# A change to a kernel

A Trainium2 kernel in Tile. Each change is traced through the code before it is run; then its result is given, and at the end why.

## The inputs

From the reference program:

~~~python
D_MODEL = 1024
BATCH = 1
SEQ = 1024
DEPTH = 1
D_MIX = D_MODEL
D_A = D_MIX // 2
D_B = D_MIX - D_A
N_HEADS_A = 4
HEAD_DIM_A = D_A // N_HEADS_A
CHUNK = 128
N_GROUPS_B = 4
GROUP_DIM_B = D_B // N_GROUPS_B
D_IN = 3 * D_A + 2 * D_B
EPS = 1e-6
kernel_name = "hybrid_gmlp_fnet_encoder_layer"
_first_inputs = setup_inputs
_narrow_inputs = setup_inputs
_drawn_inputs = setup_inputs
def setup_inputs(seed: int = 0) -> dict:
    key = jax.random.key(seed)
    ks = jax.random.split(key, 16)
    f32 = jnp.float32
    x = jax.random.normal(ks[0], (BATCH, SEQ, D_MODEL), f32)
    pre_g = 1.0 + 0.02 * jax.random.normal(ks[1], (DEPTH, D_MODEL), f32)
    post_g = 1.0 + 0.02 * jax.random.normal(ks[2], (DEPTH, D_MODEL), f32)
    w_in = jax.random.normal(ks[3], (DEPTH, D_MODEL, D_IN), f32) * D_MODEL ** -0.5
    ln_g = 1.0 + 0.02 * jax.random.normal(ks[4], (DEPTH, D_A), f32)
    ln_b = 0.02 * jax.random.normal(ks[5], (DEPTH, D_A), f32)
    w_s = jax.random.normal(ks[6], (DEPTH, N_HEADS_A, CHUNK, CHUNK), f32) * CHUNK ** -0.5
    b_s = 0.02 * jax.random.normal(ks[7], (DEPTH, N_HEADS_A, CHUNK), f32)
    w_f = jax.random.normal(ks[8], (DEPTH, N_GROUPS_B, GROUP_DIM_B, GROUP_DIM_B), f32) * GROUP_DIM_B ** -0.5
    b_f = 0.02 * jax.random.normal(ks[9], (DEPTH, N_GROUPS_B, GROUP_DIM_B), f32)
    w_out = jax.random.normal(ks[10], (DEPTH, D_MIX, D_MODEL), f32) * D_MIX ** -0.5
    return {"x": x, "pre_g": pre_g, "post_g": post_g, "w_in": w_in,
            "ln_g": ln_g, "ln_b": ln_b, "w_s": w_s, "b_s": b_s,
            "w_f": w_f, "b_f": b_f, "w_out": w_out}
def setup_inputs(seed=0):
    import zlib
    import numpy as np
    out = dict(_first_inputs(seed))
    spreads = {}
    factors = {}
    for name, (base, spread) in spreads.items():
        noise = np.random.default_rng([zlib.crc32(name.encode()), seed]).standard_normal(out[name].shape)
        drawn = base * np.exp(spread * noise) if base else spread * noise
        out[name] = __import__('jax').numpy.asarray(drawn.astype(out[name].dtype))
    for name, factor in factors.items():
        out[name] = (out[name] * factor).astype(out[name].dtype)
    return out
def setup_inputs(seed=0):
    out = dict(_narrow_inputs(seed))
    wider = {'post_g': 4.42, 'ln_g': 7.21, 'ln_b': 6.11, 'b_s': 6.78, 'b_f': 4.28}
    for name, times in wider.items():
        mean = out[name].mean()
        out[name] = (mean + times * (out[name] - mean)).astype(out[name].dtype)
    return out
def setup_inputs(seed=0):
    import zlib
    import numpy as np
    out = dict(_drawn_inputs(seed))
    spreads = {}
    factors = {}
    for name, (base, spread) in spreads.items():
        noise = np.random.default_rng([zlib.crc32(name.encode()), seed]).standard_normal(out[name].shape)
        drawn = base * np.exp(spread * noise) if base else spread * noise
        out[name] = __import__('jax').numpy.asarray(drawn.astype(out[name].dtype))
    for name, factor in factors.items():
        out[name] = (out[name] * factor).astype(out[name].dtype)
    return out
~~~

## The kernel

This version passes the check below.

~~~python
from contextlib import ExitStack
import concourse.bass as bass
import concourse.tile as tile
from concourse import mybir
from concourse.masks import make_identity
from concourse._compat import with_exitstack
F32 = mybir.dt.float32
F32R = mybir.dt.float32r
AF = mybir.ActivationFunctionType
ALU = mybir.AluOpType
PE = mybir.EngineType.PE
P = 128
S = 1024
D = 1024
KT = D // P
EPS = 1e-6
WARM = 9
RSQRT2 = 0.7071067811865476
@with_exitstack
def encoder_layer_kernel(
    ctx: ExitStack,
    tc: tile.TileContext,
    xT: bass.AP,
    x: bass.AP,
    w_nat: bass.AP,
    w_fea: bass.AP,
    w_out: bass.AP,
    w_sT: bass.AP,
    w_f: bass.AP,
    vec: bass.AP,
    b_s: bass.AP,
    post_g: bass.AP,
    dft: bass.AP,
    out: bass.AP,
):
    nc = tc.nc
    big = ctx.enter_context(tc.tile_pool(name="big", bufs=1))
    con = ctx.enter_context(tc.tile_pool(name="con", bufs=1))
    sm = ctx.enter_context(tc.tile_pool(name="sm", bufs=4))
    ps = ctx.enter_context(tc.tile_pool(name="ps", bufs=8, space=bass.MemoryType.PSUM))
    NS = 40
    def slot(name, shape=(P, 1024), dt=F32):
        return big.tile(list(shape), dt, tag="S", name=name, bufs=NS)
    def raw_slot(name):
        return big.tile([P, 1024], F32, tag="raw", name=name, bufs=4)
    def bank(name):
        return ps.tile([P, 512], F32, tag="ps", name=name)
    def split(src, hi, lo, hi_on_act=True):
        if hi_on_act:
            nc.scalar.copy(hi, src)
        else:
            nc.vector.tensor_copy(hi, src)
        nc.vector.tensor_tensor(lo, src, hi.bitcast(F32), op=ALU.subtract)
    def mm3(o, lh, ll, rh, rl, start, stop):
        nc.tensor.matmul(o, lh, rh, start=start, stop=False)
        nc.tensor.matmul(o, lh, rl, start=False, stop=False)
        nc.tensor.matmul(o, ll, rh, start=False, stop=stop)
    xr0 = raw_slot("xr0")
    wv0 = raw_slot("wv0")
    vec_sb = con.tile([P, 20], F32, name="vec_sb")
    nc.sync.dma_start(xr0[:, 0:512], xT[0, :, 0:512])
    nc.sync.dma_start(wv0[:, 0:512], w_nat[1, 0])
    nc.gpsimd.dma_start(vec_sb, vec)
    nc.sync.dma_start(xr0[:, 512:1024], xT[0, :, 512:1024])
    pre_g, ln_g, b_f, ln_b = (vec_sb[:, a:b] for a, b in ((0, 8), (8, 12), (12, 16), (16, 20)))
    ones = con.tile([P, P], F32, name="ones")
    nc.vector.memset(ones, 1.0)
    ones_r = con.tile([P, P], F32R, name="ones_r")
    nc.scalar.copy(ones_r, ones)
    expo = con.tile([P, 8], F32, name="expo")
    nc.gpsimd.memset(expo, -0.5)
    eps = con.tile([P, 1], F32, name="eps")
    nc.gpsimd.memset(eps, EPS)
    ident = con.tile([P, P], F32, name="ident")
    make_identity(nc, ident)
    def rsqrt(dst, src):
        nc.gpsimd.tensor_tensor(dst, src, expo[:, 0:src.shape[1]], op=ALU.pow)
    pe_order = tc.manual_schedule(engines={PE})
    ctx.enter_context(pe_order)
    warm = bank("warm")
    for i in range(WARM):
        nc.tensor.matmul(warm[:, 0:P], ones, ones, start=True, stop=True)
    halves = [slice(0, 512), slice(512, 1024)]
    hh, hl, wv = [], [], []
    sq = slot("sq")
    for kt in range(KT):
        if kt == 0:
            xr = xr0
        else:
            xr = raw_slot(f"xr{kt}")
            nc.sync.dma_start(xr, xT[kt])
        if kt % 2 == 0:
            wr = wv0 if kt == 0 else raw_slot(f"wv{kt}")
            wv.append((slot(f"wvh{kt}", (P, 2, 512), F32R), slot(f"wvl{kt}", (P, 2, 512), F32R)))
        wrv = wr.rearrange("p (k n) -> p k n", k=2)[:, kt % 2]
        wh, wl = (t[:, kt % 2] for t in wv[-1])
        if kt > 0:
            nc.sync.dma_start(wrv, w_nat[1, kt])
        h = slot(f"hh{kt}", dt=F32R)
        l = slot(f"hl{kt}", dt=F32R)
        hh.append(h)
        hl.append(l)
        if kt == 0:
            split(wrv, wh, wl, hi_on_act=False)
        for sl in (halves if kt == 0 else [slice(0, 1024)]):
            nc.scalar.activation(h[:, sl], xr[:, sl], AF.Copy, scale=pre_g[:, kt:kt + 1])
            nc.vector.scalar_tensor_tensor(l[:, sl], xr[:, sl], pre_g[:, kt:kt + 1], h[:, sl].bitcast(F32), op0=ALU.mult, op1=ALU.subtract)
        if kt > 0:
            split(wrv, wh, wl)
        if kt == 0:
            nc.scalar.activation(sq, xr, AF.Square)
        else:
            sq1 = slot(f"sq{kt}")
            nc.scalar.activation(sq1, xr, AF.Square)
            nc.vector.tensor_tensor(sq, sq, sq1, op=ALU.add)
    sqh = slot("sqh", dt=F32R)
    sql = slot("sql", dt=F32R)
    split(sq, sqh, sql)
    def tok(t, t1):
        return t[:, t1::8]
    def chunk(t, c):
        return t[:, c * P:(c + 1) * P]
    def row_sum(o, hi, lo, sl):
        nc.tensor.matmul(o, ones_r, hi[:, sl], start=True, stop=False)
        nc.tensor.matmul(o, ones_r, lo[:, sl], start=False, stop=True)
    rcol = con.tile([P, 16], F32, name="rcol")
    msq = con.tile([P, 8], F32, name="msq")
    R = con.tile([P, S], F32, name="R")
    Rq = slot("Rq")
    def stat_rows(i):
        prow = bank(f"prow{i}")
        row_sum(prow, sqh, sql, halves[i])
        nc.scalar.copy(Rq[:, halves[i]], prow)
    def diagonal(o, t, scale):
        nc.vector.scalar_tensor_tensor(sm.tile([P, P], F32, name="junk", bufs=2), t, scale, ident, op0=ALU.mult, op1=ALU.mult, accum_out=o)
    def stat_finish():
        for i in range(8):
            diagonal(msq[:, i:i + 1], chunk(Rq, i), 1.0 / D)
        nc.vector.tensor_scalar_add(msq, msq, EPS)
        rsqrt(rcol[:, 0:8], msq)
    def rstd_row():
        nc.scalar.activation(R, Rq, AF.Sqrt, bias=eps, scale=1.0 / D)
        nc.vector.reciprocal(R, R)
        t = slot("newton")
        nc.vector.tensor_tensor(t, R, R, op=ALU.mult)
        nc.vector.scalar_tensor_tensor(t, Rq, D * EPS, t, op0=ALU.add, op1=ALU.mult)
        nc.vector.tensor_scalar(t, t, -0.5 / D, 1.5, op0=ALU.mult, op1=ALU.add)
        nc.vector.tensor_tensor(R, R, t, op=ALU.mult)
        for i in range(8):
            diagonal(rcol[:, 8 + i:9 + i], tok(R, i), 1.0)
    v = []
    def v_finish(c, pv):
        if c % 2 == 0:
            v.append(slot(f"v{c}", (P, 2, 512)))
        vt = v[-1][:, c % 2]
        nc.scalar.activation(vt, pv, AF.Gelu, scale=rcol[:, c:c + 1])
        st = sm.tile([P, 6], F32, name="st")
        nc.vector.bn_stats(st, vt)
        mv = sm.tile([P, 2], F32, name="mv")
        nc.vector.bn_aggr(mv, st)
        ve = sm.tile([P, 1], F32, name="ve")
        nc.vector.tensor_scalar_add(ve, mv[:, 1:2], EPS)
        rs = sm.tile([P, 1], F32, name="rs")
        rsqrt(rs, ve)
        nc.vector.tensor_scalar(vt, vt, mv[:, 0:1], rs, op0=ALU.subtract, op1=ALU.mult)
    def v_step(pv, c, kt):
        wh, wl = (t[:, kt % 2] for t in wv[kt // 2])
        mm3(pv, chunk(hh[kt], c), chunk(hl[kt], c), wh, wl, kt == 0, kt == KT - 1)
    def load_pair(src, name):
        wr = raw_slot(f"{name}r")
        nc.sync.dma_start(wr.rearrange("p (k n) -> p k n", k=2), src.rearrange("k p n -> p k n"))
        wh = slot(f"{name}h", (P, 2, 512), F32R)
        wl = slot(f"{name}l", (P, 2, 512), F32R)
        split(wr.rearrange("p (k n) -> p k n", k=2), wh, wl)
        return wh, wl
    ws_sb = con.tile([P, 512], F32, name="ws_sb")
    Tb = con.tile([P, 512], F32, name="Tb")
    cs_sb = con.tile([P, 2, P], F32, name="cs_sb")
    wf_sb = con.tile([P, 512], F32, name="wf_sb")
    def const_load():
        nc.sync.dma_start(ws_sb, w_sT)
        nc.sync.dma_start(Tb, b_s.broadcast_to([P, 512]))
        nc.sync.dma_start(cs_sb, dft[:, 1040:1296].rearrange("p (a b) -> p a b", a=2))
        nc.sync.dma_start(wf_sb, w_f)
    pvs = [bank(f"pv{c}") for c in range(7)]
    for cs in (range(4), range(4, 7)):
        for term in range(3):
            for c in cs:
                nc.tensor.matmul(pvs[c], chunk((hl if term == 2 else hh)[0], c), wv[0][term == 1][:, 0], start=term == 0, stop=False)
    for kt in range(1, KT):
        for c in range(7):
            v_step(pvs[c], c, kt)
            if kt == KT - 1:
                v_finish(c, pvs[c])
            if kt == 5 and c in (3, 6):
                stat_rows(c // 6)
        if kt == 5:
            stat_finish()
            wz = [load_pair(w_nat[0, 2 * i:2 * i + 2], f"wz{i}") for i in range(4)]
            const_load()
            rstd_row()
    pv = bank("pv7")
    for kt in range(KT):
        v_step(pv, 7, kt)
    v_finish(7, pv)
    def feature_load(f):
        wr = raw_slot(f"wf{f}r")
        nc.sync.dma_start(wr, w_fea[f])
        wh = slot(f"wf{f}h", dt=F32R)
        wl = slot(f"wf{f}l", dt=F32R)
        split(wr, wh, wl)
        return wh, wl
    wq = [feature_load(f) for f in range(2)]
    dft_sb = slot("dft_sb", (P, 1040))
    nc.sync.dma_start(dft_sb, dft[:, 0:1040])
    z = []
    def z_block(t1):
        pz = bank(f"pz{t1}")
        for kt in range(KT):
            wh, wl = (t[:, kt % 2] for t in wz[kt // 2])
            mm3(pz, tok(hh[kt], t1), tok(hl[kt], t1), wh, wl, kt == 0, kt == KT - 1)
        if t1 % 2 == 0:
            z.append(slot(f"z{t1}", (P, 2, 512)))
        nc.scalar.activation(z[-1][:, t1 % 2], pz, AF.Copy, scale=rcol[:, 8 + t1:9 + t1])
    Z = []
    def dft_group(g):
        H = slot(f"H{g}", (P, 8, 130))
        for j in range(4):
            ph = bank(f"ph{g}{j}")
            for i, t1 in enumerate((j, j + 4)):
                nc.tensor.matmul(ph[:, i * 130:(i + 1) * 130], z[t1 // 2][:, t1 % 2, g * P:(g + 1) * P], dft_sb[:, t1 * 130:(t1 + 1) * 130], start=i == 0, stop=i == 1, skip_group_check=True)
            nc.scalar.copy(H[:, j::4, :], ph[:, 0:260].rearrange("p (i n) -> p i n", i=2))
        T = slot(f"T{g}", (P, 8, 130))
        nc.vector.tensor_tensor(T[:, 4:8], H[:, 0:4], H[:, 4:8], op=ALU.add)
        nc.vector.tensor_tensor(H[:, 4:8], H[:, 0:4], H[:, 4:8], op=ALU.subtract)
        nc.vector.tensor_tensor(T[:, 0:2], T[:, 4:6], T[:, 6:8], op=ALU.add)
        nc.vector.tensor_tensor(T[:, 2:4], T[:, 4:6], T[:, 6:8], op=ALU.subtract)
        Zg = slot(f"Z{g}", (P, 2, 8, 65))
        def ri(t):
            return t.rearrange("p (r k) -> p r k", r=2)
        def zz(a, b):
            if a <= b:
                flat = Zg.rearrange("p r k n -> p (r k) n")
                return flat[:, a:a + 8 + (b - a) + 1:8 + (b - a), :]
            flat = Zg.rearrange("p r k n -> p (r k) n")
            return flat[:, a:b + 8 + 1:8 + b - a, :]
        def tt(o, a, b, op):
            nc.vector.tensor_tensor(o, a, b, op=op)
        c0, d0, c1, d1 = (ri(T[:, i]) for i in range(4))
        b0, b1, b2, b3 = (ri(H[:, 4 + i]) for i in range(4))
        p_, m_, ep, em = (ri(T[:, 4 + i]) for i in range(4))
        tt(zz(0, 0), c0, d0, ALU.add)
        tt(zz(4, 4), c0, d0, ALU.subtract)
        tt(zz(2, 6), c1, d1[:, ::-1], ALU.add)
        tt(zz(6, 2), c1, d1[:, ::-1], ALU.subtract)
        tt(p_, b1, b3, ALU.add)
        tt(m_, b1, b3, ALU.subtract)
        tt(ep, b0, b2[:, ::-1], ALU.add)
        tt(em, b0, b2[:, ::-1], ALU.subtract)
        np_, nm = c0, c1
        tt(np_, m_, p_[:, ::-1], ALU.add)
        tt(nm, m_, p_[:, ::-1], ALU.subtract)
        def stt(o, n, c, e):
            nc.vector.scalar_tensor_tensor(o, n, c, e, op0=ALU.mult, op1=ALU.add)
        stt(zz(1, 7), np_, RSQRT2, ep)
        stt(zz(5, 3), np_, -RSQRT2, ep)
        stt(zz(7, 1), nm, RSQRT2, em)
        stt(zz(3, 5), nm, -RSQRT2, em)
        Z.append(Zg)
    cw = {}
    def channel_dft():
        cwh = slot("cwh", (P, 2, 512), F32R)
        cwl = slot("cwl", (P, 2, 512), F32R)
        for i in range(2):
            pc = bank(f"pc{i}")
            mm3(pc, csh[:, i], csl[:, i], wfh, wfl, True, True)
            split(pc, cwh[:, i], cwl[:, i])
            cw[i] = (cwh[:, i], cwl[:, i])
    def gate_bias():
        pt = bank("pt")
        row_sum(pt, wss[:, 0], wss[:, 1], slice(0, 512))
        for hd in range(4):
            sl = slice(hd * P, (hd + 1) * P)
            nc.vector.scalar_tensor_tensor(Tb[:, sl], pt[:, sl], ln_b[:, hd:hd + 1], Tb[:, sl], op0=ALU.mult, op1=ALU.add)
    wss = slot("wss", (P, 2, 512), F32R)
    split(ws_sb, wss[:, 0], wss[:, 1])
    for t1 in range(8):
        z_block(t1)
        if t1 == 4:
            gate_bias()
    def feature_tile(f, epilogue, between=None):
        wh, wl = wq[f]
        for half, sl in enumerate(halves):
            pf = bank(f"pf{f}{half}")
            for kt in range(KT):
                ks = slice(kt * P, (kt + 1) * P)
                mm3(pf, wh[:, ks], wl[:, ks], hh[kt][:, sl], hl[kt][:, sl], kt == 0, kt == KT - 1)
            if between and half == 0:
                between()
            epilogue(half, sl, pf)
        if f + 2 < 12:
            wq.append(feature_load(f + 2))
    Bf = []
    def fourier_group(g):
        Bg = slot(f"B{g}", (P, 8, P))
        Bf.append(Bg)
        gs = slice(g * P, (g + 1) * P)
        zs = Z[g]
        for half in range(2):
            pp = bank(f"pp{g}{half}")
            pq = bank(f"pq{g}{half}")
            for o, r in ((pp, 0), (pq, 1)):
                zh, zl = (t[:, r, half * 4:half * 4 + 4, :] for t in zs)
                mm3(o[:, 0:260], cw[r][0][:, gs], cw[r][1][:, gs], zh, zl, True, True)
            pb = sm.tile([P, 4, 65], F32, name="pb", bufs=2)
            nc.scalar.activation(pb.rearrange("p k n -> p (k n)"), pp[:, 0:260], AF.Identity, bias=b_f[:, g:g + 1])
            qv = pq[:, 0:260].rearrange("p (k n) -> p k n", k=4)
            nc.vector.tensor_tensor(Bg[:, half * 4:half * 4 + 4, 0:65], pb, qv, op=ALU.add)
            lo = 4 - half * 4
            rev = Bg[:, lo:lo + 4, 127:64:-1][:, ::-1, :]
            nc.vector.tensor_tensor(rev, pb[:, :, 1:64], qv[:, :, 1:64], op=ALU.subtract)
    A = {}
    def gate_head(hd):
        A[hd] = slot(f"A{hd}")
        hs = slice(hd * P, (hd + 1) * P)
        tb = Tb[:, hs].unsqueeze(1).broadcast_to([P, 4, P])
        for half, sl in enumerate(halves):
            pg = bank(f"pg{hd}{half}")
            for i in range(4):
                c = half * 4 + i
                nc.tensor.matmul(pg[:, i * P:(i + 1) * P], v[c // 2][:, c % 2, hs], ws_sb[:, hs], start=i == 0, stop=i == 3, skip_group_check=True)
            nc.vector.scalar_tensor_tensor(A[hd][:, sl].rearrange("p (c n) -> p c n", c=4), pg.rearrange("p (c n) -> p c n", c=4), ln_g[:, hd:hd + 1], tb, op0=ALU.mult, op1=ALU.add)
    mh, ml = [], []
    def scaled(pf, sl, func):
        t = sm.tile([P, 512], F32, name="t", bufs=4)
        nc.vector.tensor_tensor(t, pf, R[:, sl], op=ALU.mult)
        nc.scalar.activation(t, t, func)
        return t
    def u_epilogue(f):
        def run(half, sl, pf):
            t = scaled(pf, sl, AF.Gelu)
            nc.vector.tensor_tensor(A[f][:, sl], A[f][:, sl], t, op=ALU.mult)
        return run
    def g_epilogue(f, src):
        m0 = slot(f"mh{f}", dt=F32R)
        m1 = slot(f"ml{f}", dt=F32R)
        mh.append(m0)
        ml.append(m1)
        def run(half, sl, pf):
            t = scaled(pf, sl, AF.Silu)
            nc.vector.tensor_tensor(t, t, src[:, sl], op=ALU.mult)
            split(t, m0[:, sl], m1[:, sl])
        return run
    for f in range(4):
        feature_tile(f, u_epilogue(f), lambda: gate_head(f))
        dft_group(f)
        if f == 1:
            wfs = slot("wfs", (P, 2, 512), F32R)
            css = slot("css", (P, 2, 2, P), F32R)
            wfh, wfl, csh, csl = wfs[:, 0], wfs[:, 1], css[:, 0], css[:, 1]
            split(wf_sb, wfh, wfl)
            split(cs_sb, csh, csl)
    channel_dft()
    for f in range(4, 8):
        zs = slot(f"Zh{f - 4}", (P, 2, 8, 65), F32R), slot(f"Zl{f - 4}", (P, 2, 8, 65), F32R)
        split(Z[f - 4], *zs)
        Z[f - 4] = zs
        feature_tile(f, g_epilogue(f - 4, A[f - 4]))
        fourier_group(f - 4)
    woh, wol = [[], []], [[], []]
    def out_load(half, i):
        wr = raw_slot(f"wo{half}{i}")
        wrv = wr.rearrange("p (k n) -> p k n", k=2)
        nc.sync.dma_start(wrv, w_out[2 * i:2 * i + 2, :, half * 512:(half + 1) * 512].rearrange("k p n -> p k n"))
        wh = slot(f"wo{half}{i}h", (P, 2, 512), F32R)
        wl = slot(f"wo{half}{i}l", (P, 2, 512), F32R)
        split(wrv, wh, wl)
        woh[half].append(wh)
        wol[half].append(wl)
    for f in range(8, 12):
        feature_tile(f, g_epilogue(f - 4, Bf[f - 8].rearrange("p k n -> p (k n)")))
        out_load(0, f - 8)
    for i in range(4):
        out_load(1, i)
    pg_sb = slot("pg_sb")
    nc.sync.dma_start(pg_sb, post_g.broadcast_to([P, D]))
    nc.vector.tensor_scalar_mul(pg_sb, pg_sb, float(D) ** 0.5)
    x_t = x.rearrange("(c p) d -> c p d", c=8)
    out_t = out.rearrange("(c p) d -> c p d", c=8)
    xin, yt, ssq = {}, {}, {}
    def x_load(i):
        xin[i] = raw_slot(f"x{i}")
        nc.sync.dma_start(xin[i], x_t[i])
    def y_part(i, j, lo, hi):
        w = hi - lo
        half, a = lo // 512, lo % 512
        py = bank(f"py{i}{j}")[:, 0:w]
        ss = slice(i * P, (i + 1) * P)
        for e in range(8):
            mm3(py, mh[e][:, ss], ml[e][:, ss], woh[half][e // 2][:, e % 2, a:a + w], wol[half][e // 2][:, e % 2, a:a + w], e == 0, e == 7)
        if j == 0:
            ssq[i] = sm.tile([P, 4], F32, name="ssq")
            yt[i] = slot(f"y{i}")
        jk = sm.tile([P, 512], F32, name="jk", bufs=2)
        nc.scalar.activation(jk[:, 0:w], py, AF.Square, accum_out=ssq[i][:, j:j + 1])
        return py
    def y_scale(i, py, lo, hi):
        nc.vector.tensor_tensor(yt[i][:, lo:hi], py, pg_sb[:, lo:hi], op=ALU.mult)
    def y_tile(i, parts, outs):
        n = len(parts)
        part = sm.tile([P, 1], F32, name="part")
        rs = sm.tile([P, 1], F32, name="rsy")
        for j, (lo, hi) in enumerate(parts):
            py = y_part(i, j, lo, hi)
            if j < n - 1:
                y_scale(i, py, lo, hi)
                prev = D * EPS if j == 0 else part
                nc.vector.tensor_scalar_add(part, ssq[i][:, j:j + 1], prev)
            yield
        nc.vector.tensor_tensor(part, ssq[i][:, n - 1:n], part, op=ALU.add)
        rsqrt(rs, part)
        y_scale(i, py, lo, hi)
        for lo, hi in outs:
            nc.vector.scalar_tensor_tensor(yt[i][:, lo:hi], yt[i][:, lo:hi], rs, xin[i][:, lo:hi], op0=ALU.mult, op1=ALU.add)
            nc.sync.dma_start(out_t[i][:, lo:hi], yt[i][:, lo:hi])
        yield
    parts = [(0, 512), (512, 1024)]
    for i in range(3):
        x_load(i)
    first = [y_tile(i, parts, [(0, D)]) for i in range(2)]
    for _ in range(3):
        for g in first:
            next(g)
    for i in range(2, 8):
        if i > 2:
            x_load(i)
        last = i == 7
        for _ in y_tile(i, [(0, 512), (512, 768), (768, 1024)] if last else parts, [(0, 384), (384, 768), (768, 1024)] if last else [(0, D)]):
            pass
def _dft_consts():
    import numpy as np
    t2, t1, k2 = np.arange(128)[:, None, None], np.arange(8)[None, :, None], np.arange(65)[None, None, :]
    a = 2 * np.pi * ((k2 * (8 * t2 + t1)) % 1024) / 1024
    m = np.stack([np.cos(a), -np.sin(a)], axis=2).reshape(128, 1040)
    c = np.arange(128)
    b = 2 * np.pi * ((c[:, None] * c[None, :]) % 128) / 128
    n = 1.0 / np.sqrt(1024.0 * 128.0)
    return np.concatenate([m, n * np.cos(b), n * np.sin(b)], axis=1).astype(np.float32)
def kernel(**inputs):
    import numpy as np
    import concourse.bacc as _bacc
    from concourse.bass_utils import run_bass_kernel_spmd as _run
    a = {k: np.asarray(v) for k, v in inputs.items()}
    x = a["x"][0]
    w = a["w_in"][0]
    u, v, ga, z, gb = (w[:, i * 512:(i + 1) * 512] for i in range(5))
    fea = np.concatenate([u, ga, gb], axis=1).reshape(8, 128, 12, 128).transpose(2, 1, 0, 3).reshape(12, 128, 1024)
    arrays = {
        "xT": x.T.reshape(8, 128, 1024),
        "x": x,
        "w_nat": np.stack([z.reshape(8, 128, 512), v.reshape(8, 128, 512)]),
        "w_fea": fea,
        "w_out": a["w_out"][0].reshape(8, 128, 1024),
        "w_sT": a["w_s"][0].transpose(2, 0, 1).reshape(128, 512),
        "w_f": a["w_f"][0].transpose(1, 0, 2).reshape(128, 512),
        "vec": np.concatenate([a["pre_g"].reshape(8, 128).T, a["ln_g"].reshape(4, 128).T, a["b_f"].reshape(4, 128).T, a["ln_b"].reshape(4, 128).T], axis=1),
        "b_s": a["b_s"].reshape(1, 512),
        "post_g": a["post_g"].reshape(1, 1024),
        "dft": _dft_consts(),
    }
    arrays = {f"in_{k}": np.ascontiguousarray(v) for k, v in arrays.items()}
    nc = _bacc.Bacc("TRN2", target_bir_lowering=False, num_devices=1)
    args = {k[3:]: nc.dram_tensor(k, v.shape, mybir.dt.from_np(v.dtype), kind="ExternalInput").ap() for k, v in arrays.items()}
    args["out"] = nc.dram_tensor("out_0", (S, D), F32, kind="ExternalOutput").ap()
    with tile.TileContext(nc) as tc:
        encoder_layer_kernel(tc, **args)
    r = _run(nc, [arrays], core_ids=[0])
    return r.results[0]["out_0"].reshape(1, S, D)
~~~

## The check

Each version is built for the chip and then run in the instruction-level simulator with its race detector on. The run must end, and the outputs must be finite and agree with the reference within bounds. A version can fail by a data race, a semaphore race, a deadlock, NaN or inf, wrong values, a read of memory that it has not written, or a refusal by the build. The simulator fills memory that was never written with NaN and refuses most reads of bytes that still belong to an earlier tile. Tile gives a tile its slot at its first write; tiles of one tag take their slots in the order in which the code first writes them, while other ready work may be reordered; a deadlock over slots is found when the kernel is built. The race detector takes semaphore waits and drains, with what follows from them, as order. Queue order serves between TensorE's matmuls and transposes, except in the row-tile case below; on another engine it does not order a compute instruction's write after an earlier compute instruction's read, whatever the distance. It also counts as data races, when nothing orders them, two engines on one PSUM bank and 32-partition quadrant, reads included; two matmuls from different row tiles of one tiling mode into one bank and quadrant; and two Pool instructions in which different Q7 cores both read or both write the same 16 partitions, the cores being counted from each operand's start partition. A wait on an engine's compute instruction covers its earlier compute instructions. Most reads of SBUF or PSUM bytes last written under another tensor's name are refused, padding included.

## Change 1, to the kernel above

~~~diff
--- before.py
+++ after.py
@@ -38,9 +38,11 @@
     con = ctx.enter_context(tc.tile_pool(name="con", bufs=1))
     sm = ctx.enter_context(tc.tile_pool(name="sm", bufs=4))
     ps = ctx.enter_context(tc.tile_pool(name="ps", bufs=8, space=bass.MemoryType.PSUM))
-    NS = 40
+    NS = 36
     def slot(name, shape=(P, 1024), dt=F32):
         return big.tile(list(shape), dt, tag="S", name=name, bufs=NS)
+    def tmp(name, shape=(P, 1024), dt=F32):
+        return big.tile(list(shape), dt, tag="tmp", name=name, bufs=4)
     def raw_slot(name):
         return big.tile([P, 1024], F32, tag="raw", name=name, bufs=4)
     def bank(name):
@@ -82,7 +84,7 @@
         nc.tensor.matmul(warm[:, 0:P], ones, ones, start=True, stop=True)
     halves = [slice(0, 512), slice(512, 1024)]
     hh, hl, wv = [], [], []
-    sq = slot("sq")
+    sq = tmp("sq")
     for kt in range(KT):
         if kt == 0:
             xr = xr0
@@ -110,11 +112,11 @@
         if kt == 0:
             nc.scalar.activation(sq, xr, AF.Square)
         else:
-            sq1 = slot(f"sq{kt}")
+            sq1 = tmp(f"sq{kt}")
             nc.scalar.activation(sq1, xr, AF.Square)
             nc.vector.tensor_tensor(sq, sq, sq1, op=ALU.add)
-    sqh = slot("sqh", dt=F32R)
-    sql = slot("sql", dt=F32R)
+    sqh = tmp("sqh", dt=F32R)
+    sql = tmp("sql", dt=F32R)
     split(sq, sqh, sql)
     def tok(t, t1):
         return t[:, t1::8]
@@ -126,7 +128,7 @@
     rcol = con.tile([P, 16], F32, name="rcol")
     msq = con.tile([P, 8], F32, name="msq")
     R = con.tile([P, S], F32, name="R")
-    Rq = slot("Rq")
+    Rq = tmp("Rq")
     def stat_rows(i):
         prow = bank(f"prow{i}")
         row_sum(prow, sqh, sql, halves[i])
@@ -141,7 +143,7 @@
     def rstd_row():
         nc.scalar.activation(R, Rq, AF.Sqrt, bias=eps, scale=1.0 / D)
         nc.vector.reciprocal(R, R)
-        t = slot("newton")
+        t = tmp("newton")
         nc.vector.tensor_tensor(t, R, R, op=ALU.mult)
         nc.vector.scalar_tensor_tensor(t, Rq, D * EPS, t, op0=ALU.add, op1=ALU.mult)
         nc.vector.tensor_scalar(t, t, -0.5 / D, 1.5, op0=ALU.mult, op1=ALU.add)
@@ -210,27 +212,34 @@
         wl = slot(f"wf{f}l", dt=F32R)
         split(wr, wh, wl)
         return wh, wl
-    wq = [feature_load(f) for f in range(2)]
-    dft_sb = slot("dft_sb", (P, 1040))
-    nc.sync.dma_start(dft_sb, dft[:, 0:1040])
     z = []
+    def z_gather(t1):
+        g = tmp(f"zgh{t1}", (P, KT, P), F32R), tmp(f"zgl{t1}", (P, KT, P), F32R)
+        for kt in range(KT):
+            for o, h in zip(g, (hh[kt], hl[kt])):
+                nc.vector.tensor_copy(o[:, kt], tok(h.bitcast(F32), t1))
+        return g
+    zg = {0: z_gather(0)}
     def z_block(t1):
+        if t1 < 7:
+            zg[t1 + 1] = z_gather(t1 + 1)
+        gh, gl = zg[t1]
         pz = bank(f"pz{t1}")
         for kt in range(KT):
             wh, wl = (t[:, kt % 2] for t in wz[kt // 2])
-            mm3(pz, tok(hh[kt], t1), tok(hl[kt], t1), wh, wl, kt == 0, kt == KT - 1)
+            mm3(pz, gh[:, kt], gl[:, kt], wh, wl, kt == 0, kt == KT - 1)
         if t1 % 2 == 0:
             z.append(slot(f"z{t1}", (P, 2, 512)))
         nc.scalar.activation(z[-1][:, t1 % 2], pz, AF.Copy, scale=rcol[:, 8 + t1:9 + t1])
     Z = []
     def dft_group(g):
-        H = slot(f"H{g}", (P, 8, 130))
+        H = tmp(f"H{g}", (P, 8, 130))
         for j in range(4):
             ph = bank(f"ph{g}{j}")
             for i, t1 in enumerate((j, j + 4)):
                 nc.tensor.matmul(ph[:, i * 130:(i + 1) * 130], z[t1 // 2][:, t1 % 2, g * P:(g + 1) * P], dft_sb[:, t1 * 130:(t1 + 1) * 130], start=i == 0, stop=i == 1, skip_group_check=True)
             nc.scalar.copy(H[:, j::4, :], ph[:, 0:260].rearrange("p (i n) -> p i n", i=2))
-        T = slot(f"T{g}", (P, 8, 130))
+        T = tmp(f"T{g}", (P, 8, 130))
         nc.vector.tensor_tensor(T[:, 4:8], H[:, 0:4], H[:, 4:8], op=ALU.add)
         nc.vector.tensor_tensor(H[:, 4:8], H[:, 0:4], H[:, 4:8], op=ALU.subtract)
         nc.vector.tensor_tensor(T[:, 0:2], T[:, 4:6], T[:, 6:8], op=ALU.add)
@@ -286,8 +295,13 @@
     split(ws_sb, wss[:, 0], wss[:, 1])
     for t1 in range(8):
         z_block(t1)
-        if t1 == 4:
+        if t1 == 1:
             gate_bias()
+            wq = [feature_load(0)]
+        elif t1 == 5:
+            wq.append(feature_load(1))
+    dft_sb = tmp("dft_sb", (P, 1040))
+    nc.sync.dma_start(dft_sb, dft[:, 0:1040])
     def feature_tile(f, epilogue, between=None):
         wh, wl = wq[f]
         for half, sl in enumerate(halves):
@@ -362,7 +376,7 @@
             split(cs_sb, csh, csl)
     channel_dft()
     for f in range(4, 8):
-        zs = slot(f"Zh{f - 4}", (P, 2, 8, 65), F32R), slot(f"Zl{f - 4}", (P, 2, 8, 65), F32R)
+        zs = tmp(f"Zh{f - 4}", (P, 2, 8, 65), F32R), tmp(f"Zl{f - 4}", (P, 2, 8, 65), F32R)
         split(Z[f - 4], *zs)
         Z[f - 4] = zs
         feature_tile(f, g_epilogue(f - 4, A[f - 4]))
@@ -382,7 +396,7 @@
         out_load(0, f - 8)
     for i in range(4):
         out_load(1, i)
-    pg_sb = slot("pg_sb")
+    pg_sb = tmp("pg_sb")
     nc.sync.dma_start(pg_sb, post_g.broadcast_to([P, D]))
     nc.vector.tensor_scalar_mul(pg_sb, pg_sb, float(D) ** 0.5)
     x_t = x.rearrange("(c p) d -> c p d", c=8)
@@ -400,7 +414,7 @@
             mm3(py, mh[e][:, ss], ml[e][:, ss], woh[half][e // 2][:, e % 2, a:a + w], wol[half][e // 2][:, e % 2, a:a + w], e == 0, e == 7)
         if j == 0:
             ssq[i] = sm.tile([P, 4], F32, name="ssq")
-            yt[i] = slot(f"y{i}")
+            yt[i] = tmp(f"y{i}")
         jk = sm.tile([P, 512], F32, name="jk", bufs=2)
         nc.scalar.activation(jk[:, 0:w], py, AF.Square, accum_out=ssq[i][:, j:j + 1])
         return py
~~~

### Trace

**1. Hunks, in order.**
- `NS = 36` cuts tag "S" by four slots; `tmp` adds tag "tmp" with `bufs=4`.
- `sq`, `sq1..7`, `sqh`, `sql`, `Rq` and `newton` move to "tmp".
- `z_gather` is new. It copies strided token columns of `hh`/`hl` into contiguous F32R tiles by VectorE, and `z_block` uses those as stationary operands.
- `wq` loads move into the z loop at t1 = 1 and 5; `gate_bias` moves from t1 = 4 to t1 = 1; the `dft_sb` load moves after the loop, into "tmp".
- `H`, `T`, `Zh`, `Zl`, `pg_sb` and `y` move to "tmp".

**2. Space.** The largest S tile is still `Zg`, 2·8·65·4 = 4160 B. The largest tmp tile is `dft_sb`/`H`/`T`/`Zh`, 1040·4 = 4160 B. 36 + 4 slots of equal size equal the former 40, so the pool "big" does not grow.

**3. tmp, statistics phase.** `sq` holds one slot and sq1..3 take the rest. `sq4` waits for `sq1`, whose last reader is the add into `sq`. `sqh` and `sql` take slots of sq4 and sq5, or whichever finish, all read by adds written earlier. `Rq` can take the slot of `sq` or `sq7`; `sq` ends at the split. `newton` then sits beside `Rq`, `sqh`, `sql`. No tile here waits for a later one.

**4. tmp, gathers.** `zgh0`/`zgl0` follow `newton` and may need the `sqh`/`sql` slots, whose last readers are the `row_sum` matmuls at kt = 5, earlier in the PE order. `z_block(0)` first writes gather 1, which needs `Rq` and `newton` finished: `rstd_row` ends them. At t1 = 1 gather 2 needs `zgh0`/`zgl0`, last read by `pz0` matmuls, written before. At t1 = 6 gather 7 needs gather 5, read by `pz5`. At t1 = 7 nothing is gathered (`if t1 < 7`), and `zg[7]` exists.

**5. Are the gathered operands legal and right?** `o[:, kt]` is [P,128] F32R, written by `tensor_copy` from `tok(h.bitcast(F32), t1)`, 128 elements at step 8. The values were already rounded to F32R when `hh`/`hl` were written, so the copy keeps them, and an F32R output of `tensor_copy` is the form `split(..., hi_on_act=False)` uses. All eight kt columns are written before `gh[:, kt]` is read. Column j of `gh[:, kt]` is token 8j + t1, as `tok` gave. A tensor copy has one source, so no two-input quadrant matter arises. The products are unchanged.

**6. S through the v phase.** wv 8 + hh/hl 16 = 24; `wz` at kt = 5 gives 32; v0, v2, v4, v6 at kt = 7 give exactly 36. `wss` is the 37th: it waits for a `wv` tile, last read by the `pv7` matmuls, which need only existing tiles and a bank that a Gelu frees. After them 28 are live, and `wss` makes 29.

**7. S through the z loop.** z0: 30. At t1 = 1 `gate_bias` reads `wss` (its last use), then `feature_load(0)` brings 32, or 31 once `wss` is gone. z2: 32. z4: 33. `feature_load(1)` at t1 = 5: 35. z6: 36, and it fits because `wss` was released by the `pt` matmuls at t1 = 1. With `gate_bias` left late the fit would depend on that release differently; here it precedes. `Tb` and `ws_sb` come from `const_load`, earlier. After `pz7`, `wz` frees eight: 28.

**8. S through f = 0..3.** Live: 16 + v 4 + z 4 + wq 4 = 28. f = 0 adds A0 and Z0: 30 (load 2 replaces wq[0], whose matmuls precede). f = 1: A1, Z1, then `wfs`, `css`: 34. f = 2: A2 35, and load 4 has one free slot plus those of wq[2]; Z2 36. At f = 3, does A3, a 37th tile, have a slot? It is first written after the `pg30` matmuls, which read `v[0]` and `v[1]` for the last time (hd = 3, c = 0..3). Those two slots are free by then, so A3 does not wait on itself.

After that v frees four; Z3 brings 34; z goes, and `cwh`/`cwl` make 32, dropping to 30.

**9. tmp through the dft groups.** `dft_sb` follows gather 7 and needs gather 6, read by `pz6`. With `dft_sb` held, three slots serve H and T: H0, T0, H1, then T1 waits for H0 or T0, last read by group 0's vector ops. H is written whole (j = 0..3 covers 8 rows) before reading, and T's rows (4:8, then 0:2, 2:4) are each written before they are read. `Zh`/`Zl` pairs then rotate behind `fourier_group`, each pair freed by matmuls two groups earlier.

**10. S through f = 4..11, the tightest part.** f = 4..7 peak at 34 or so with swaps; after f = 7: hh/hl 16 + wq 4 + m 8 + B 4 = 32. After f = 8: m 10, B 3, wo 2 = 35. At f = 9 `mh5` takes the 36th and `ml5` finds none. Could this lock? Half 1's matmuls of f = 9 need `wq[9]`, `hh`, `hl` and a bank, none of them behind `ml5`; they free `wq[9]`, and `ml5` proceeds. Then B1 goes and load 11 fits: 16 + wq 4 + 12 + 2 + 2 = 36.

`out_load(0, 1)` now needs two more. The f = 10 matmuls run on `wq[10]`, already loaded, and free it. `mh6` waits again: f = 11's matmuls need only `wq[11]`, loaded before, and two banks. At most pf100, pf101, pf110, pf111 are held, four of eight, and `t` has four buffers. They free `wq[11]` and all sixteen of hh/hl. PE order has nothing between f = 10 and f = 11 needing `m`. So these are stalls, not a cycle.

**11. Tail.** wo 16 + m 16 = 32 in S. In tmp `pg_sb` holds one slot and y0, y1, y2 the rest; y3 waits for y0's output DMA, which depends on nothing later. The pair `first` uses y0 and y1 only.

**12. Closures and banks.** `wq` and `dft_sb` are assigned before `feature_tile` and `dft_group` are called. `bank` use changes only in that `pt` comes three z blocks sooner; each tile keeps a whole 2 KiB bank, the unit the Trainium skill's "PSUM" page says two engines must not share at once, and the slots are reused after Tile's waits.

**13. Weighing.** No new uninitialised read, illegal operand or value change turned up. The riskiest new access is the first write of `ml5`, `wo01` and `mh6` with 36 slots full. It is closed by the feature matmuls of f = 9..11, whose `wq` tiles were loaded ahead (`wq.append(feature_load(f + 2))`) and which wait on none of those tiles. The remaining risk is a slot deadlock; the forecast is a pass.

Verdict before the run: it passes the check (chance of passing: 83 in 100).

### Result

The version passed the check.

## Why change 1 passed

A near version deadlocked:

~~~text
DeadlockException: Deadlock detected!
Tile wo10h_1997 (needed by I-1999, InstTensorCopy from kernel.py::50) is waiting for a slot of tag 'S' of pool 'big' (bufs=24); all of that tag's slots are held by mh0_1311, mh1_1410, mh2_1509, mh3_1608, mh4_1703, mh5_1779, mh6_1855, mh7_1925, ml0_1312, ml1_1411, ml2_1510, ml3_1609, ml4_1704, ml5_1780, ml6_1856, ml7_1926, wo00h_1775, wo00l_1776, wo01h_1851, wo01l_1852, wo02h_1921, wo02l_1922, wo03h_1991, wo03l_1992.
Tile x0_2022 (needed by I-2023, InstDMACopy from kernel.py::400) is waiting for a slot of tag 'raw' of pool 'big' (bufs=4); all of that tag's slots are held by wo10_1995, wo11_2001, wo12_2007, wo13_2013.
[cut]
~~~

From that version to this one (the hunks that bear on the fault; 13 others are left out):

~~~diff
--- before.py
+++ after.py
@@ -39,7 +39,9 @@
     sm = ctx.enter_context(tc.tile_pool(name="sm", bufs=4))
     ps = ctx.enter_context(tc.tile_pool(name="ps", bufs=8, space=bass.MemoryType.PSUM))
-    NS = 24
+    NS = 36
     def slot(name, shape=(P, 1024), dt=F32):
         return big.tile(list(shape), dt, tag="S", name=name, bufs=NS)
+    def tmp(name, shape=(P, 1024), dt=F32):
+        return big.tile(list(shape), dt, tag="tmp", name=name, bufs=4)
     def raw_slot(name):
         return big.tile([P, 1024], F32, tag="raw", name=name, bufs=4)
@@ -82,7 +84,6 @@
         nc.tensor.matmul(warm[:, 0:P], ones, ones, start=True, stop=True)
     halves = [slice(0, 512), slice(512, 1024)]
-    hh, hl = (big.tile([P, KT, S], F32R, name=n) for n in ("hh", "hl"))
-    wv = []
-    sq = slot("sq")
+    hh, hl, wv = [], [], []
+    sq = tmp("sq")
     for kt in range(KT):
         if kt == 0:
@@ -98,5 +99,8 @@
         if kt > 0:
             nc.sync.dma_start(wrv, w_nat[1, kt])
-        h, l = hh[:, kt], hl[:, kt]
+        h = slot(f"hh{kt}", dt=F32R)
+        l = slot(f"hl{kt}", dt=F32R)
+        hh.append(h)
+        hl.append(l)
         if kt == 0:
             split(wrv, wh, wl, hi_on_act=False)
~~~

The place most likely to break is the end, where the output weights must all be resident. `mh`/`ml` are 16 tiles, and every y part reads all of them. `wo0*` adds 8 and `wo1*` another 8, and all are read until the last y tile, so tag "S" must hold 32 at once.

The near version had `NS = 24`, with `hh` and `hl` as two separate `big.tile([P, KT, S], ...)` tiles. Its message lists exactly 16 m tiles and 8 `wo0` tiles as holders. `wo10h` would be the 25th, and none of the 24 can go before y parts that need the `wo1` tiles. The second line follows from the first: `wo10` to `wo13` fill the four raw slots because their splits cannot finish, so `x0` waits.

This version makes `h = slot(f"hh{kt}", dt=F32R)` and its `hl` twin S tiles under `NS = 36`. After the f = 11 matmuls those sixteen slots return to the tag, and 32 of 36 suffice. `pg_sb` and `y` rotate in "tmp". In units of a slot the budget is the same: 24 + 16 before, 36 + 4 now. What changed is that the `hh`/`hl` space can be reused.

The deciding rule is in the code and the message: a slot is free only after its tile's last access, here its last reader.

On a chip. No chip run of this version is shown, and a pass in the simulator leaves that open.

The trace in hindsight. Step 11 decided it: "wo 16 + m 16 = 32 in S", with step 10 freeing "all sixteen of hh/hl". Recounted, both hold, as do the 36 peaks of steps 6, 7, 8 and 10.

One claim in step 13 is false: it says of the f = 9..11 matmuls that they "wait on none of those tiles". `wq[11]` is loaded at the end of `feature_tile(9)`, so its S tiles are first written after `ml5`, and the f = 11 matmuls therefore stand behind `ml5`. This does no harm, because the f = 9 matmuls free `wq[9]` for `ml5`. Step 6 is also wrong that `pv7` needs a bank that a Gelu frees: `warm` and `pv0` to `pv6` take the eight banks, `prow0` and `prow1` pass through the one `warm` leaves, and that bank is free for `pv7` once `prow1` is copied into `Rq`. Nothing in the slot count turns on it.

Step 11 leaves out tag "raw", which the near message also names; here the `wo1` splits can finish and free it. The pass settles the slot-deadlock doubt of steps 10 and 13 for the build.

To carry over. When tiles are moved between tags or `NS` is cut, count at the last phase every tile that is held until the end, and check that tiles dead by then give their slots back to the tag that needs them.
